# A change to a kernel

A Trainium2 kernel in Tile. Each change is traced through the code before it is run; then its result is given, and at the end why.

## The inputs

From the reference program:

~~~python
D_MODEL = 1024
BATCH = 1
SEQ = 256
DEPTH = 1
ATT_Q_HEADS = 8
ATT_KV_HEADS = 2
ATT_HEAD_DIM = 64
WINDOW = 128
ATT_BLOCK = 128
GLA_HEADS = 4
GLA_DK = 64
GLA_DV = 128
GLA_GATE_RANK = 16
GLA_GATE_NORMALIZER = 16.0
GLA_CHUNK = 64
N_EXPERTS = 32
TOP_K = 4
D_EXPERT = 1024
SWIGLU_LIMIT = 7.0
SWIGLU_ALPHA = 1.702
MOE_BLOCK = 128
NORM_EPS = 1e-6
ATT_WIDTH = ATT_Q_HEADS * ATT_HEAD_DIM
ATT_KV_WIDTH = ATT_KV_HEADS * ATT_HEAD_DIM
GLA_K_WIDTH = GLA_HEADS * GLA_DK
GLA_V_WIDTH = GLA_HEADS * GLA_DV
MIX_WIDTH = ATT_WIDTH + GLA_V_WIDTH
IN_SPLITS = (ATT_WIDTH, ATT_KV_WIDTH, ATT_KV_WIDTH, GLA_K_WIDTH, GLA_K_WIDTH, GLA_V_WIDTH, GLA_V_WIDTH, GLA_GATE_RANK)
IN_WIDTH = 2 * ATT_WIDTH + 2 * ATT_KV_WIDTH + 2 * GLA_K_WIDTH + 2 * GLA_V_WIDTH + GLA_GATE_RANK - ATT_WIDTH
D_FF = 2816
A_HEADS = 8
A_HEAD_DIM = 64
A_WIDTH = A_HEADS * A_HEAD_DIM
MOBA_BLOCK = 256
MOBA_TOPK = 3
Q_CHUNK = 64
G_GROUPS = 8
G_CHUNK = 128
G_WIDTH = 512
G_GROUP_DIM = G_WIDTH // G_GROUPS
def setup_inputs(seed=0):
    out = dict(first_inputs(seed))
    for name, value in second_inputs(seed + 1).items():
        if name != "x":
            out[name + "_2"] = value
    return out
def setup_inputs(seed=0):
    import zlib
    import numpy as np
    out = dict(_drawn_inputs(seed))
    spreads = {}
    factors = {'g_post_mix': 4.626,
     'g_post_ffn': 8.0,
     'g_gla_norm': 2.715,
     'sinks': 4.359,
     'b_router': 3.606,
     'b_mlp1': 7.807,
     'b_mlp2': 8.0,
     'ffn1_norm_2': 2.792,
     'mix_norm_2': 2.812,
     'gmlp_ln_g_2': 8.0,
     'gmlp_ln_b_2': 45.82,
     'gmlp_b_s_2': 3.798,
     'b_gate_2': 8.0,
     'ffn2_norm_2': 3.149}
    for name, (base, spread) in spreads.items():
        noise = np.random.default_rng([zlib.crc32(name.encode()), seed]).standard_normal(out[name].shape)
        drawn = base * np.exp(spread * noise) if base else spread * noise
        out[name] = __import__('jax').numpy.asarray(drawn.astype(out[name].dtype))
    for name, factor in factors.items():
        out[name] = (out[name] * factor).astype(out[name].dtype)
    return out
~~~

## The kernel

This version passes the check below. Parts that the changes do not touch are left out, as marked.

~~~python
from contextlib import ExitStack
import numpy as np
import concourse.bass as bass
import concourse.tile as tile
from concourse import mybir
from concourse.bass import ds
from concourse._compat import with_exitstack
F32 = mybir.dt.float32
F32R = mybir.dt.float32r
BF16 = mybir.dt.bfloat16
I32 = mybir.dt.int32
U32 = mybir.dt.uint32
AF = mybir.ActivationFunctionType
OP = mybir.AluOpType
# ... lines 15 to 40 left out
def body(ctx: ExitStack, tc: tile.TileContext, I, out, dbg=None, n_experts=NE):
# ... lines 42 to 46 left out
    const = ctx.enter_context(tc.tile_pool(name="const", bufs=1))
# ... lines 48 to 61 left out
    FC = S4.enter_context(tc.tile_pool(name="first", bufs=1, side="right"))
# ... lines 63 to 68 left out
    def wps(name):
        if len(banks) == 1:
            return banks["w"].tile([128, 512], F32, name=name, tag="w")
        tags = banks["tags"]
        tags.append(tags.pop(0))
        return banks["w"].tile([128, 512], F32, name=name, tag=tags[-1], bufs=1)
# ... lines 75 to 85 left out
    def load_more():
        while state["loaded"] < len(chunks) and slots:
            i = state["loaded"]
            s = slots.pop(0)
            if i >= s[2]:
                continue
# ... lines 92 to 97 left out
            for _ in range(small_at.get(i, 0)):
                if small:
                    nc.sync.dma_start(*small.pop(0))
    def raw(key):
        return tiles[where[key]]
    def done(key):
        slots.append(slot_of[where[key]])
        load_more()
# ... lines 106 to 116 left out
    def add_ada(i, k):
        add(("ada", i, k), (flat(2048), w_ada[k * 128:(k + 1) * 128, i * 2048:(i + 1) * 2048]))
# ... lines 119 to 204 left out
    ones = const.tile([128, 128], F32, name="ones")
# ... lines 206 to 208 left out
    nc.vector.memset(ones, 1.0)
    nc.vector.memset(avg, 1.0 / D)
    pat = [[1, 128]]
    nc.gpsimd.affine_select(ident, ones, pat, OP.is_equal, 0.0, base=0, channel_multiplier=-1)
    nc.gpsimd.affine_select(upper, ones, pat, OP.is_ge, 0.0, base=0, channel_multiplier=-1)
# ... lines 214 to 253 left out
    def split(pool, src, shape, name, tag, bufs, hi_view=None):
        hi = pool.tile(shape, F32R, name=name + "h", tag=tag + "h", bufs=bufs)
        lo = pool.tile(shape, F32R, name=name + "l", tag=tag + "l", bufs=bufs)
        nc.scalar.activation(hi, src, AF.Copy)
        nc.vector.tensor_tensor(lo, src, hi.bitcast(F32), op=OP.subtract)
        return hi, lo
    def mm3(ps, wl, xl, nk, first=True, k0=0):
        (wh, wo), (xh, xo) = wl, xl
        for k in range(nk):
            for a, b in ((wh(k), xh[:, k0 + k, :]), (wh(k), xo[:, k0 + k, :]), (wo(k), xh[:, k0 + k, :])):
                nc.tensor.matmul(ps, a, b, start=first, stop=False, skip_group_check=True)
                first = False
# ... lines 266 to 280 left out
    def rsqrt_of(pool, ss, n, scale):
# ... lines 282 to 284 left out
        nc.scalar.activation(y, ss, AF.Sqrt, scale=scale, bias=eps_t[:, 0:1])
        nc.vector.tensor_scalar(v, ss, scale, EPS, op0=OP.mult, op1=OP.add)
# ... lines 287 to 295 left out
    class Rstd:
# ... lines 297 to 299 left out
        def add(self, c, square):
# ... lines 301 to 303 left out
            nc.tensor.matmul(self.p[32 * g:32 * g + 32, :T], avg, square, start=(c < 4), stop=(c >= 4),
                             tile_position=(0, 32 * g), skip_group_check=True)
# ... lines 306 to 326 left out
        def rows_sb(self):
            rs = self.pool.tile([128, T], F32, name="rs", tag="rs", bufs=1)
            nc.scalar.activation(rs, self.rows(), AF.Copy)
            return rs
    def down3(banks, w, xh, xl, first):
        wh, wl = w
        for c in range(KD):
            o = banks[c // 2][:, (c % 2) * 256:(c % 2) * 256 + 256]
            cs = slice(c * 128, (c + 1) * 128)
            f = first and c % 2 == 0
# ... lines 337 to 342 left out
    class Units:
# ... lines 344 to 349 left out
        def high_to(self, n):
            while self.highs < min(n, len(self.items)):
# ... lines 352 to 356 left out
                else:
                    both = self.pool.tile([128, 2048], F32R, name="u", tag=f"{self.tag}{self.highs % self.bufs}", bufs=1)
                    hi, self.low_of[self.highs] = both[:, 0:1024], both[:, 1024:2048]
                nc.scalar.activation(hi if spec is None else spec(hi), view(raw(key)), AF.Copy)
                self.got[self.highs] = hi
                self.highs += 1
        def emit_to(self, n):
            while self.lows < min(n, len(self.items)):
# ... lines 365 to 372 left out
                nc.vector.tensor_tensor(vl, view(raw(key)), vh.bitcast(F32), op=OP.subtract)
                self.got[self.lows] = (hi, lo)
                self.lows += 1
                if last:
                    done(key)
        def get(self, i):
            self.high_to(i + 1 + self.ahead + self.high)
            self.emit_to(i + 1 + self.ahead)
            return self.got.pop(i)
# ... lines 382 to 404 left out
    class Normed:
# ... lines 406 to 410 left out
        def high(self, c0, c1, x=None):
            for c in range(c0, c1):
                nc.scalar.activation(self.hi[:, c, :], self.x[:, c, :] if x is None else x[:, c - c0, :], AF.Copy,
                                     scale=self.gain(c))
# ... lines 415 to 424 left out
    class Pipe:
        def __init__(self):
            self.steps = []
        def start(self, g):
            if next(g, self) is not self:
                self.steps.append(g)
        def tick(self):
            self.steps = [g for g in self.steps if next(g, self) is not self]
        def drain(self):
            while self.steps:
                self.tick()
    class Attention:
        def __init__(self, pool, bank, qT, kT, v, mask, scale, sink, hi, lo):
            self.pool, self.bank, self.qT, self.kT, self.v, self.mask = pool, bank, qT, kT, v, mask
            self.scale, self.sink, self.hi, self.lo = scale, sink, hi, lo
        def step(self, i):
# ... lines 441 to 458 left out
            if self.sink is None:
                nc.vector.scalar_tensor_tensor(nm, m, -1.0, self.scale[:, :, None].to_broadcast([128, 2, 2]),
# ... lines 461 to 465 left out
                nc.vector.tensor_scalar(nm, m, -1.0, None, op0=OP.mult)
            yield
            if self.sink is not None:
                nc.scalar.activation(es, es, AF.Exp)
            for h, b, sl in parts:
                nc.scalar.activation(S[:, h, sl], ps[h][:, sl], AF.Exp, bias=nm[:, b, h:h + 1],
                                     scale=0.125 if self.scale is None else self.scale[:, b:b + 1],
                                     accum_out=l[:, b, h:h + 1])
            yield
            if self.sink is not None:
                nc.vector.tensor_tensor(l, l, es, op=OP.add)
            nc.vector.reciprocal(rl, l)
            yield
            for h, b, sl in parts:
                nc.scalar.activation(S[:, h, sl], S[:, h, sl], AF.Copy, scale=rl[:, b, h:h + 1])
            yield
            PT = pool.tile([128, 2, 3, 128], F32, name="PT", tag="PT", bufs=1)
            for h in range(2):
                pt = wps("ptp")
                for s in range(3):
                    transpose(pt[:, s * 128:(s + 1) * 128], S[:, h, s * 128:(s + 1) * 128])
                nc.scalar.activation(PT[:, h], pt[:, :384].rearrange("p (s q) -> p s q", s=3), AF.Copy)
            yield
            po = self.bank("pvo")
            for b in range(2):
                for s in range(2):
                    o = po[64 * s:64 * s + 64, :]
                    v = self.v(i, s, b)
                    if b == 0:
                        nc.tensor.matmul(o[:, 0:256], v, PT[:, s, 0:2, :], start=True, stop=False, skip_group_check=True)
                    else:
                        nc.tensor.matmul(o[:, 128:256], v, PT[:, s, 2, :], start=False, stop=True,
                                         skip_group_check=True)
            yield
            nc.scalar.activation(self.hi[:, i, :], po[:, :T], AF.Copy)
            nc.vector.tensor_tensor(self.lo[:, i, :], po[:, :T], self.hi[:, i, :].bitcast(F32), op=OP.subtract)
    def gain_row(dst, i):
        for q in range(2):
            p = wps("gp")
            for c in range(4):
                nc.tensor.matmul(p[:, c * 128:(c + 1) * 128], gs[:, i, 4 * q + c:4 * q + c + 1].to_broadcast([128, 128]),
                                 ident, start=(c == 0), stop=(c == 3), skip_group_check=True)
            yield
            nc.scalar.activation(dst[q], p, AF.Copy)
    modT = const.tile([128, 48], F32, name="modT")
    vT = const.tile([128, 128], F32, name="vT")
    gs = const.tile([128, 4, 8], F32, name="gs")
    lbias = const.tile([128, NE], F32, name="lbias")
    xT = xpool.tile([128, KD, T], F32, name="xT", tag="xb")
    def whole(j):
        return lambda t: t.rearrange("p (k n) -> p k n", n=256)[:, :, j * 128:(j + 1) * 128]
    def k128(t):
        return t.rearrange("p (k n) -> p k n", n=128)
    def k264(t):
        return t.rearrange("p (k s n) -> p k s n", s=2, n=64)
    with ExitStack() as ph:
        P = ph.enter_context(tc.tile_pool(name="pre", bufs=1, side="right"))
        pipe = Pipe()
        mixh = P.tile([128, 8, T], F32R, name="mixh")
        mixl = P.tile([128, 8, T], F32R, name="mixl")
        S0 = ph.enter_context(ExitStack())
        h1h = h1.tile([128, KD, T], F32R, name="h1h")
        h1l = h1.tile([128, KD, T], F32R, name="h1l")
        sq = E.tile([128, KD, T], F32, name="sq")
        p = acc("cp")
        nc.tensor.transpose(p[:, 0:32], cvec, ident[0:32, 0:32])
        cT = P.tile([128, 8], F32, name="cT")
        nc.vector.tensor_copy(cT, p[:, 0:8])
        ce = P.tile([128, 8], F32, name="ce")
        nc.scalar.activation(ce, cT, AF.Sigmoid)
        cpad = P.tile([128, KD, 32], F32, name="cpad")
        nc.vector.memset(cpad, 0.0)
        nc.vector.tensor_tensor(cpad[:, :, 0], cT, ce, op=OP.mult)
        ps = [wps("xp") for _ in range(4)]
        for b in range(2):
            for c in range(KD):
                transpose(ps[c // 2][:, (c % 2) * 256 + b * 128:(c % 2) * 256 + b * 128 + 128],
                          x_tok[:, b, c * 128:(c + 1) * 128])
        for q in range(4):
            v = ps[q].rearrange("p (a t) -> p a t", a=2)
# ... lines 546 to 551 stand in the diff
            p = modp[i]
            for k in ks:
                w = raw(("ada", i, k))
                for g in range(4):
                    nc.tensor.matmul(p[32 * g:32 * g + 32, :], cpad[:, k, :], w[:, g * 512:(g + 1) * 512],
                                     start=(k == 0), stop=(k == KD - 1), tile_position=(0, 32 * g))
                done(("ada", i, k))
        def modulated(i):
            ms = P.tile([128, 512], F32, name="ms", tag="ms", bufs=1)
            nc.vector.tensor_copy(ms, modp.pop(i))
            yield
            pt = wps("modt")
            for b in range(4):
                transpose(pt[:, b * 128:(b + 1) * 128], ms[:, b * 128:(b + 1) * 128])
            yield
            r0 = row["b_ada"] + 16 * i
            nc.vector.tensor_tensor(modT[:, 16 * i:16 * i + 16].rearrange("p (g b) -> p b g", g=4),
                                    pt.rearrange("p (b g r) -> p b g r", b=4, g=4)[:, :, :, 0],
                                    vT[:, r0:r0 + 16].rearrange("p (g b) -> p b g", g=4), op=OP.add)
        U = Units(Y, 3, 2)
        def k264(t):
            return t.rearrange("p (k s n) -> p k s n", s=2, n=64)
        for j in range(2):
            for a in range(2):
                U.plan(("q", j), (lambda a: lambda t: t.rearrange("p (k s h n) -> p k s h n", s=2, h=2, n=64)[:, :, :, a, :])(a),
                       a == 1, k264)
        for j in (2, 4, 3, 5, 6, 7, 8):
            for a in range(2):
                U.plan(("in", j), whole(a), a == 1, k128)
        st = Rstd(E, acc)
        modulate(0, range(0, 2))
        for c in range(KD):
            st.add(c, sq[:, c, :])
        st.part_out()
        modulate(0, range(2, 3))
        st.tokens()
        modulate(0, range(3, 4))
        rs = st.rows()
        xn = sq
        for c in range(0, KD, 2):
            nc.vector.tensor_tensor(xn[:, c:c + 2, :], xT[:, c:c + 2, :], rs[:, None, :].to_broadcast([128, 2, T]),
                                    op=OP.mult)
        slots.append((xpool, "xb", state["moe_start"]))
        load_more()
        p = acc("vp")
        transpose(p[:, 0:128], vecs)
        nc.vector.tensor_copy(vT, p[:, 0:128])
        modulate(0, range(4, KD))
        U.high_to(2)
        pipe.start(modulated(0))
        pipe.drain()
        dump("mod0", modT[:, 0:16])
        nc.vector.scalar_tensor_tensor(gs[:, 0, :], modT[:, 8:16], 1.0, vT[:, 0:8], op0=OP.add, op1=OP.mult)
        ts = {}
        for c in range(KD + 1):
            if c < KD:
                t = ts[c] = E.tile([128, T], F32, name="nt", tag="nt", bufs=3)
                if c % 2:
                    nc.scalar.activation(t, xn[:, c, :], AF.Identity, scale=gs[:, 0, c:c + 1], bias=modT[:, c:c + 1])
                else:
                    nc.vector.tensor_scalar(t, xn[:, c, :], gs[:, 0, c:c + 1], modT[:, c:c + 1], op0=OP.mult, op1=OP.add)
                nc.scalar.activation(h1h[:, c, :], t, AF.Copy)
            if c in (1, 6):
                U.emit_to(c // 6 + 1)
            if c:
                nc.vector.tensor_tensor(h1l[:, c - 1, :], ts.pop(c - 1), h1h[:, c - 1, :].bitcast(F32), op=OP.subtract)
        S2.close()
        Z = S0.enter_context(tc.tile_pool(name="att", bufs=1, side="right"))
        qT = P.tile([128, 4, T], F32, name="qT", tag="qT")
        kT = P.tile([128, T], F32, name="kT", tag="kT")
        gqT = P.tile([128, 2, T], F32, name="gqT", tag="gqT")
        gkT = P.tile([128, 2, T], F32, name="gkT", tag="gkT")
        av = P.tile([128, 2, 128], F32, name="av", tag="av")
        gv = P.tile([128, 2, 512], F32, name="gv", tag="gv")
        sgT = P.tile([128, 4, T], F32, name="sgT", tag="sgT")
        sinks = sink_b.rearrange("p (s i) -> p i s", s=2)
        bps = wps
        A = Attention(Z, acc, qT, lambda i: kT, lambda i, s, b: av[:, b, 64 * s:64 * s + 64], mask1_b, None,
                      lambda i: sinks[:, i, :], mixh[:, 0:4, :], mixl[:, 0:4, :])
        def to_tok(src, dst):
# ... lines 632 to 636 left out
        def logit_shift():
            p = bps("lb")
            for k in range(KD):
                nc.tensor.matmul(p[:, 0:NE], modT[:, 24 + k:25 + k].to_broadcast([128, 128]), w_rt[:, k, :],
                                 start=(k == 0), stop=(k == KD - 1))
            yield
            nc.vector.tensor_tensor(lbias, p[:, 0:NE], rout_b, op=OP.add)
# ... lines 644 to 675 left out
        def gla_gate():
            pg = bps("gap")
            for k in range(0, KD, 4):
                for j, h in enumerate((h1h, h1l)):
                    for g in range(4):
                        nc.tensor.matmul(pg[32 * g:32 * g + 32, :T], w_ga[:, k + g, :],
                                         h[:, k + g, :].bitcast(F32),
                                         start=(k + j == 0), stop=(k + j == 5), tile_position=(0, 32 * g),
# ... lines 684 to 745 left out
        def gla_keys(j):
# ... lines 747 to 752 left out
            nc.scalar.activation(late["kdt"][:, :, j, :], pk[:, :256].rearrange("p (b c) -> p b c", b=2), AF.Copy)
# ... lines 754 to 760 left out
                                     gv[r, n // 2, j * 256:(j + 1) * 256], start=(j == 0), stop=False,
                                     skip_group_check=True)
                yield
                for s in range(2):
                    d = slice(64 * s, 64 * s + 64)
                    for j in range(2):
                        o = sts[d, n, j, s * 128:(s + 1) * 128]
                        pv = pkv[d, j * 256 + s * 128:j * 256 + (s + 1) * 128]
                        if n == 0:
                            nc.vector.tensor_copy(o, pv)
                        else:
                            nc.vector.scalar_tensor_tensor(o, sts[d, n - 1, j, s * 128:(s + 1) * 128],
                                                           dec[d, 4 * j + n:4 * j + n + 1], pv, op0=OP.mult, op1=OP.add)
        def gla_out():
            o_sb = late["o"] = P.tile([128, 2, 4, 128], F32, name="o_sb", tag="qT")
            for b in range(2):
                po = bps("po")
                for h in range(4):
                    nc.tensor.matmul(po[:, h * 128:(h + 1) * 128], AT[:, h, b, :], gv[:, b, h * 128:(h + 1) * 128],
                                     start=(h == 0), stop=False, skip_group_check=True)
                for j in range(2):
                    for c in range(2):
                        n = 2 * b + c
                        if n == 0:
                            continue
                        nc.tensor.matmul(po[64 * c:64 * c + 64, j * 256:(j + 1) * 256], qe[:, j, n * 64:(n + 1) * 64],
                                         sts[:, n - 1, j, :], start=False, stop=False, skip_group_check=True)
                yield
                nc.scalar.activation(o_sb[:, b], po.rearrange("p (h v) -> p h v", h=4), AF.Copy)
                scr = Z.tile([128, 4, 128], F32, name="scr", tag="gexp", bufs=2)
                nc.scalar.activation(scr, po.rearrange("p (h v) -> p h v", h=4), AF.Square, scale=128.0 ** -0.5)
                nc.vector.tensor_reduce(ss[:, b * 4:b * 4 + 4], scr, axis=AX.X, op=OP.add)
            nc.vector.tensor_scalar(ss, ss, EPS, None, op0=OP.add)
            r = rsqrt(Z, ss, 8, "gr")
            for h in range(4):
                for b in range(2):
                    nc.vector.scalar_tensor_tensor(o_sb[:, b, h, :], o_sb[:, b, h, :], r[:, b * 4 + h:b * 4 + h + 1],
                                                   glan_b, op0=OP.mult, op1=OP.mult)
                if h % 2 == 0:
                    yield
        def gla_end(h):
            pt = bps("ot")
            for b in range(2):
                transpose(pt[:, b * 128:(b + 1) * 128], late["o"][:, b, h, :])
            yield
            of = Z.tile([128, T], F32, name="of", tag=("ks", "kd", "qs", "bT")[h])
            nc.vector.scalar_tensor_tensor(of, pt[:, :T], 0.5, sgT[:, h, :], op0=OP.mult, op1=OP.mult)
            nc.scalar.activation(mixh[:, 4 + h, :], of, AF.Copy)
            yield
            nc.vector.tensor_tensor(mixl[:, 4 + h, :], of, mixh[:, 4 + h, :].bitcast(F32), op=OP.subtract)
        gs1 = []
        def gain_rows():
            nc.vector.tensor_tensor(gs[:, 1, :], modT[:, 16:24], vT[:, 8:16], op=OP.mult)
            yield
            gs1.extend(P.tile([128, 512], F32, name="gs1", tag=t) for t in ("gqT", "gkT"))
            yield from gain_row(gs1, 1)
        def gains():
            nc.vector.scalar_tensor_tensor(gs[:, 2, :], modT[:, 32:40], 1.0, vT[:, 16:24], op0=OP.add, op1=OP.mult)
            nc.vector.tensor_tensor(gs[:, 3, :], modT[:, 40:48], vT[:, 24:32], op=OP.mult)
            nc.vector.tensor_tensor(w_rt, w_rt, gs[:, 2, :][:, :, None].to_broadcast([128, KD, NE]), op=OP.mult)
            yield
        def both(*steps):
            for g in steps:
                yield from g
        start = {
            0: [first_biases],
            1: [gla_gate],
            5: [lambda: A.step(0)],
            7: [lambda: A.step(1)],
            9: [lambda: A.step(2), gla_scale],
            11: [lambda: A.step(3)],
            12: [lambda: gla_keys(0)],
            13: [lambda: gla_keys(1), lambda: gla_scores(0)],
            14: [lambda: gla_scores(1)],
            15: [lambda: gla_scores(2), gla_states],
            16: [lambda: gla_scores(3)],
            17: [gla_out],
        }
        modulations = {3: 1, 5: 2, 7: 2, 9: 2, 11: 2, 13: 2, 15: 2, 17: 3}
        left = [(i, k) for i in (1, 2) for k in range(KD)]
# ... lines 841 to 849 stand in the diff
            mm3(ps[:, :T], pair(w), (h1h, h1l), KD)
            pipe.tick()
            z = ps[:, :T]
            if u < 4:
                nc.scalar.activation(qT[:, u, :], z, AF.Copy)
            elif u == 4:
                nc.scalar.activation(kT, z, AF.Copy)
            elif u == 5 or 10 <= u < 14:
                tmp = Y.tile([128, T], F32, name="vtmp", tag="vtmp", bufs=2)
                nc.scalar.activation(tmp, z, AF.Copy)
                pipe.start(later(to_tok(tmp, av if u == 5 else gv[:, :, (u - 10) * 128:(u - 9) * 128])))
            elif u < 8:
                nc.scalar.activation(gkT[:, u - 6, :], z, AF.Copy)
            elif u < 10:
                nc.scalar.activation(gqT[:, u - 8, :], z, AF.Copy, scale=0.125)
            else:
                i = u - 14
                nc.scalar.activation(sgT[:, i, :], z, AF.Tanh, scale=0.5)
                nc.vector.scalar_tensor_tensor(sgT[:, i, :], sgT[:, i, :], 1.0, z, op0=OP.add, op1=OP.mult)
            for g in start.get(u, ()):
                pipe.start(g())
            modulate_some(modulations.get(u, 0))
        S1.close()
        more_slots(rst, "ringb", NB, state["moe_end"])
        Y = rst.enter_context(tc.tile_pool(name="ringc", bufs=1))
        U = Units(Y, NC, 1, tag="ringc")
        for j in range(4):
            rows2(U, ("out", j))
        pipe.tick()
        parts = ((0, 0), (1, 0), (0, 1), (1, 1))
        y_ps = [acc("y") for _ in parts]
        def out_k(k, w, n):
            b, h = parts[n]
            t, cs = slice(b * 128, (b + 1) * 128), slice(h * 512, (h + 1) * 512)
            for i, (x, v) in enumerate(((mixh, w[0]), (mixl, w[0]), (mixh, w[1]))):
                nc.tensor.matmul(y_ps[n], x[:, k, t], v[:, cs], start=(k + i == 0), stop=(k + i == 9),
                                 skip_group_check=True)
        for k in range(6):
            if k == 4:
                pipe.drain()
                S0.close()
                more_slots(rst, "ringd", ND, state["moe_end"])
                dump("mixT", mixh.bitcast(F32))
                load_table(AF.Sqrt)
            w = U.get(k)
            for n in range(4):
                out_k(k, w, n)
            pipe.tick()
# ... lines 898 to 903 stand in the diff
            b, h = parts[n]
            sq = P.tile([128, 512], F32, name="sq1", tag="ms", bufs=1)
            nc.scalar.activation(sq, x, AF.Square, accum_out=ssum[:, i, h, b:b + 1])
        def gained(n):
            nc.vector.tensor_tensor(ys[n], y_ps[n], gs1[parts[n][1]], op=OP.mult)
        for n, (b, h) in enumerate(parts):
            for k in (6, 7):
                out_k(k, w[k - 6], n)
            squares(0, y_ps[n], n)
            if n == 3:
                r = token_rstd(P, 0)
            else:
                gained(n)
        slots.extend((Y, f"ringc{i}", state["moe_end"]) for i in range(NC))
        load_more()
        for n, (b, h) in enumerate(parts):
            xv = x_tok[:, b, h * 512:(h + 1) * 512]
            if n == 2:
                gained(3)
            nc.vector.scalar_tensor_tensor(xv, ys[n], r[:, b:b + 1], xv, op0=OP.mult, op1=OP.add)
            squares(1, xv, n)
    S4.close()
    def vcol(name):
        return lambda c: vT[:, row[name] + c:row[name] + c + 1]
    order = {}
    seq1, seq2 = [], []
    def plan_block():
        def reg(name):
            order[name] = len(U.items)
        def plan_ffn(n, seq):
            for f in range(NF):
                seq.append(("gu", f))
                if f == 2:
                    seq.append(("d", 0))
                if f > 1 and (n == 1 or f < NF - 2):
                    seq.append(("d", f - 1))
            seq.extend(("d", f) for f in range(NF - 1 if n == 1 else NF - 3, NF))
            for kind, f in seq:
                p, a = divmod(f, 2)
                if kind == "gu":
                    for s in ("g", "u"):
                        reg((s, n, f))
                        U.plan((s, n, p), whole(a), a == 1, k128)
                else:
                    reg(("d", n, f))
                    U.plan(("d", n, p), (lambda a: lambda t: t[:, a * 1024:(a + 1) * 1024])(a), a == 1)
        plan_ffn(1, seq1)
        for s, js in (("in2", IN2), ("gate", range(8))):
            for j in js:
                for a in range(2):
                    reg((s, j, a))
                    U.plan((s, j), whole(a), a == 1, k128)
        for j in range(2):
            for a in range(2):
                for s in ("ba", "bg"):
                    reg((s, j, a))
                    U.plan((s, j), (lambda a: lambda t: t.rearrange("p (k n) -> p k n", n=512)[:, :, a * 256:(a + 1) * 256])(a),
                           a == 1, lambda t: t.rearrange("p (k n) -> p k n", n=256))
        for j in range(4):
            for a in range(2):
                reg(("out2", j, a))
                U.plan(("out2", j), whole(a), a == 1, k128)
        plan_ffn(2, seq2)
    def swiglu(F, n, xn, seq, down, each=None, y=None):
        sp = {}
        gups = {}
        st = Stats(B, acc) if y is None else Rstd(B, acc, y)
        known = 1 if y is None else 2
        rs = None
        def act(f, halves=((0, 2),)):
            gu = F.tile([128, 2, T], F32, name="gu", tag="gu", bufs=2)
            s = F.tile([128, T], F32, name="fs", tag="fs", bufs=2)
            for a0, a1 in halves:
                p = gups[f][a0][:, a0 * T:a1 * T].rearrange("p (a t) -> p a t", t=T)
                nc.vector.tensor_tensor(gu[:, a0:a1, :], p,
                                        rs[:, None, :].to_broadcast([128, a1 - a0, T]), op=OP.mult)
                if a0 == 0:
                    nc.scalar.activation(s, gu[:, 0, :], AF.Sigmoid)
                    nc.vector.tensor_tensor(s, gu[:, 0, :], s, op=OP.mult)
                if a1 == 1:
                    yield
# ... lines 985 to 987 left out
        for kind, f in seq:
            if kind == "gu":
                last = f == NF - 1
                gups[f] = [acc("gu") if y is not None and f < 2 else wps("gu")] * 2
                if last:
                    gups[f] = gups[f][0], wps("gu")
                mm3(gups[f][0][:, 0:T], pair(U.get(order[("g", n, f)])), xn.pair, KD)
# ... lines 995 to 1005 left out
                mm3(gups[f][1][:, T:2 * T], pair(U.get(order[("u", n, f)])), xn.pair, KD, first=last)
# ... lines 1007 to 1014 left out
    def ffn1(x, xn, x_out, gain, y):
        dps = []
        def down(f, sp):
            if not dps:
                dps.extend(acc("dn") for _ in range(4))
            down3(dps, U.get(order[("d", 1, f)]), *sp, f == 0)
# ... lines 1021 to 1032 left out
    with ExitStack() as ph:
# ... lines 1034 to 1046 left out
        def gather_rows(sel, w, between=None):
            ps = []
            for q in range(2):
                p = wps("xrp")
                if q == 0:
# ... lines 1052 to 1059 left out
                    first = p
                else:
                    for n, pn in ((0, p), (1, first)):
# ... lines 1063 to 1067 left out
                    ps += [p, first]
            return ps
        def gather_out(ps, w):
            xr = []
            for q in range(2):
                xr.append(P.tile([128, 512], F32, name="xr", tag="yl" if q else "yh", bufs=1))
                nc.scalar.activation(xr[q][0:w, :], ps[1 + q][0:w, :], AF.Copy, scale=ps[0][0:w, :])
            return ps[1:], xr
        def gather_half(ps, q, w, xgs):
# ... lines 1077 to 1079 left out
            for i, xg in enumerate(xgs):
                for c in range(4):
                    k = 4 * q + c
                    at = p[:, c * w + i * CAP:c * w + (i + 1) * CAP]
                    if c < 2:
                        nc.scalar.activation(xg[:, k, :], at, AF.Identity, scale=gs[:, 2, k:k + 1],
                                             bias=modT[:, 24 + k:25 + k])
                    elif c == 2:
# ... lines 1088 to 1093 left out
        def gather_few(sel, w, xg):
# ... lines 1095 to 1099 left out
            p = wps("xrp")
            for b in range(2):
                for x in (x_hi, x_lo):
                    for g in range(n):
                        nc.tensor.matmul(p[w * g:w * g + w, 0:m], ys[:, b], x[:, b, g * m:(g + 1) * m].bitcast(F32),
                                         start=(b == 0 and x is x_hi), stop=(b == 1 and x is x_lo),
                                         skip_group_check=True, tile_position=(0, w * g))
            xr = P.tile([128, 512], F32, name="xr", tag="yh", bufs=1)
            nc.scalar.activation(xr[:, 0:m], p[:, 0:m], AF.Copy)
            m //= 128
            qs = [p, wps("xrt")]
# ... lines 1111 to 1113 left out
            for c in range(m):
# ... lines 1115 to 1120 left out
                else:
                    for g in range(n):
                        k = m * g + c
                        nc.scalar.activation(xg[:, k, :], at[:, g], AF.Identity, scale=gs[:, 2, k:k + 1],
# ... lines 1125 to 1135 left out
        nc.gpsimd.affine_select(strict, ones, pat, OP.is_gt, 0.0, base=0, channel_multiplier=-1)
# ... lines 1137 to 1144 left out
        pl = wps("pl")
        for h in range(2):
# ... lines 1147 to 1150 left out
            nc.scalar.activation(x1[:, 4 * h:4 * h + 2, :], pts[2 * h].rearrange("p (a t) -> p a t", a=2), AF.Copy)
# ... lines 1152 to 1154 left out
        for c in range(KD):
            g = c % 4
            nc.tensor.matmul(pl[32 * g:32 * g + 32, :T], w_rt[:, c, :], x1[:, c, :], start=(c < 4), stop=(c >= 4),
                             tile_position=(0, 32 * g), skip_group_check=True)
        lpart = P.tile([128, T], F32, name="lpart", tag="og")
        nc.scalar.activation(lpart, pl[:, :T], AF.Copy)
        pl = wps("pl2")
# ... lines 1162 to 1166 left out
        for p in o_ps:
            nc.tensor.matmul(p, oh3[96:128, 0:1].to_broadcast([32, 128]), b13[96:128, 0:512], start=True, stop=False,
                             skip_group_check=True, tile_position=(96, 0))
# ... lines 1170 to 1172 left out
        def up_start(us, w, e):
            for u, i, c in blocks(us, w):
                nc.tensor.matmul(u, oh3[:, e:e + 1].to_broadcast([128, w]), b13[:, i * 512:(i + 1) * 512], start=True,
                                 stop=False, skip_group_check=True, tile_position=(0, c))
# ... lines 1177 to 1182 left out
        for h in range(2):
            for b in range(2):
                cs = slice(h * 512, (h + 1) * 512)
                nc.scalar.activation(x_hi[:, b, cs], x_tok[:, b, cs], AF.Copy)
# ... lines 1187 to 1203 left out
        for b in range(2):
            with nc.allow_low_precision(reason="zeros and ones"):
                nc.vector.tensor_reduce(M[:, b, :], oh[:, b].rearrange("p k e -> p e k"), axis=AX.X, op=OP.add)
        pp = wps("pp")
# ... lines 1208 to 1250 left out
        def slots_of(e, sel, w, pm):
            for b in range(2):
                for c in range(128 // w):
                    nc.tensor.matmul(pm[w * c:w * c + w, 0:2], sel[:, b, :].bitcast(F32), gt2[:, b, e, :],
                                     start=(b == 0), stop=(b == 1), skip_group_check=True, tile_position=(0, w * c))
# ... lines 1256 to 1258 left out
        def glu(us, a_sb, rs=(0,)):
            for r in rs:
# ... lines 1261 to 1266 left out
                nc.scalar.activation(s, g, AF.Sigmoid, scale=1.702)
# ... lines 1268 to 1270 left out
        def turn(a_sb, rs, aT, pt):
            for r in rs:
                for h in range(2):
                    transpose(pt[:, (2 * r + h) * 128:(2 * r + h + 1) * 128], a_sb[:, r, h * 128:(h + 1) * 128])
                nc.scalar.activation(aT[:, r * 256:(r + 1) * 256], pt[:, r * 256:(r + 1) * 256], AF.Copy)
        def down_q(yp, w, wt, q, aT, part=None):
# ... lines 1277 to 1279 left out
            for h in range(2):
                a = aT[:, (2 * r + h) * 128 + c * w:(2 * r + h) * 128 + (c + 1) * w]
                for d in range(n):
                    o = h * D + d * m
                    if part is not None:
                        if o // 512 != part:
                            continue
                        o %= 512
                    nc.tensor.matmul(yp[w * d:w * d + w, 0:m], a, wt[:, o:o + m],
                                     start=(q + h == 0), stop=(q + h == 4), skip_group_check=True,
                                     tile_position=(0, w * d))
        def rows_out(yp, w, tg):
# ... lines 1292 to 1294 left out
            nc.scalar.activation(yh, yp[:, 0:m], AF.Copy, scale=tg[:, 1:2])
# ... lines 1296 to 1300 left out
        def spread(rows, w, sg, by_bank=False):
            n = 128 // w
            for g in range(n // 2):
# ... lines 1304 to 1308 left out
                for y, b, dh in steps:
                    p = slice(w * dh, w * dh + w)
                    nc.tensor.matmul(o_part(b, dh, n), sg[p, b * 128:(b + 1) * 128], y[p, :], start=False,
                                     stop=False, skip_group_check=True, tile_position=(w * dh, 0))
# ... lines 1313 to 1317 left out
        def next_slots(e, q, done):
            nc.vector.tensor_scalar(q[:, :, e:e + 1], q[:, :, e:e + 1], -float(done), None, op0=OP.add)
            sel = select(lambda b: q[:, b, e:e + 1][:, :, None], 1, MORE, "selx", 1)[:, :, 0]
            pm = wps("pm")
# ... lines 1322 to 1324 left out
        def further(e, ax):
# ... lines 1326 to 1335 left out
            us = [wps("v")]
            up_start(us, MORE, e)
            for k in range(KD):
                for u, i, c in blocks(us, MORE):
                    nc.tensor.matmul(u, xgx[:, k, :], load(("m1", e, k), i), start=False, stop=(k == KD - 1),
                                     skip_group_check=True, tile_position=(0, c))
            glu(us, ax)
            aTx = P.tile([128, 256], F32, name="aTx", tag="s", bufs=1)
            turn(ax, (0,), aTx, wps("apt"))
            yp = wps("yp")
# ... lines 1346 to 1359 left out
        for e in range(n_experts):
# ... lines 1361 to 1366 left out
            def up(i, ks, us=us, xg=xg, e=e, j=j):
                for k in ks:
                    for u, n, c in blocks(us, CAP)[2 * i:2 * i + 2]:
                        nc.tensor.matmul(u, xg[j][:, k, :], raw(("m1", e, k))[:, n * 512:(n + 1) * 512],
                                         start=False, stop=(k == KD - 1), skip_group_check=True, tile_position=(0, c))
# ... lines 1372 to 1378 left out
            def up_more(ks, e=e):
                vs = [wps("v")]
                if 0 in ks:
                    up_start(vs, MORE, e)
                for k in ks:
                    for u, n, c in blocks(vs, MORE):
                        nc.tensor.matmul(u, xgx[:, k, :], raw(("m1", e, k))[:, n * 512:(n + 1) * 512], start=(k == 4),
                                         stop=(k % 4 == 3), skip_group_check=True, tile_position=(0, c))
                return vs[0]
            vx = P.tile([128, 512], F32, name="vx", tag="aT", bufs=1)
            with tc.If(more > 0):
                next_slots(e, q1, CAP)
                nc.scalar.activation(vx, up_more(range(4)), AF.Copy)
            done(("m1", e, 0))
            for k in range(1, 4):
                up(0, (k,))
                up(1, (k,))
                done(("m1", e, k))
# ... lines 1397 to 1409 left out
            if e == n_experts - 1:
                for k in range(4, KD):
                    up(0, (k,))
                    up(1, (k,))
                    done(("m1", e, k))
# ... lines 1415 to 1418 left out
            else:
# ... lines 1420 to 1425 left out
                for k in range(4, KD):
                    up(1, (k,))
                    done(("m1", e, k))
            if e == min(BIAS_AT, n_experts - 1):
# ... lines 1430 to 1432 left out
                pt = wps("gtp")
                for b in range(2):
                    transpose(pt[:, b * 128:(b + 1) * 128], gd[:, b].rearrange("p g e -> p (g e)"))
                nc.scalar.activation(gT, pt[:, :T], AF.Copy)
                dump("gT", gT[0:32, :])
                for g in range(2):
                    if g:
                        between()
                    for b in range(2):
                        for q in (g, g + 2):
                            r = slice(32 * q, 32 * q + 32)
                            nc.tensor.matmul(o_part(b, q, 4), gT[r, b * 128:(b + 1) * 128], b2[r, :], start=False,
                                             stop=False, skip_group_check=True, tile_position=(32 * q, 0))
# ... lines 1446 to 1450 left out
            pt = wps("apt")
# ... lines 1452 to 1457 left out
            with tc.If(more > 0):
                aTx = P.tile([128, 256], F32, name="aTx", tag="s", bufs=1)
                turn(ax, (0,), aTx, wps("apt"))
                yx = wps("yp")
                for q in range(4):
                    down_q(yx, MORE, raw(("m2", e, q)), q, aTx)
            banks["tags"] = tags
            yp = wps("yp")
            for q in range(4):
                down_q(yp, CAP, raw(("m2", e, q)), q, aT)
                done(("m2", e, q))
# ... lines 1469 to 1491 left out
        pts = [wps("x2t").rearrange("p (a t) -> p a t", a=2) for _ in range(4)]
# ... lines 1493 to 1521 left out
        for q in range(4):
# ... lines 1523 to 1525 left out
            else:
                nc.scalar.activation(x, pts[q], AF.Copy)
# ... lines 1528 to 1543 left out
    pipe = Pipe()
    with ExitStack() as mx:
# ... lines 1546 to 1570 left out
        def turned(src, dst, scale=None):
            for a in range(2):
# ... lines 1573 to 1577 left out
                if scale is None:
                    nc.scalar.activation(d, pt[:, :256].rearrange("p (b c) -> p b c", b=2), AF.Copy)
                else:
                    for b in range(2):
                        nc.scalar.activation(d[:, b, :], pt[:, b * 128:(b + 1) * 128], AF.Copy, scale=scale[:, b:b + 1])
        def gelu2(ps, rs, dst, j):
# ... lines 1584 to 1589 left out
            nc.scalar.activation(t, t, AF.Tanh, scale=0.7978845608028654 * 0.044715)
# ... lines 1591 to 1596 left out
        def values2(ps, dst):
            d = W3.tile([128, 2, T], F32, name="vt2", tag="vt2", bufs=1)
            nc.scalar.activation(d, ps, AF.Copy)
            yield
            yield from turned(d, dst, st.r.y)
        def spatial_weights(ws, wT):
            for q in range(2):
# ... lines 1604 to 1606 left out
                nc.scalar.activation(wT[:, q * 4:q * 4 + 4, :], pt.rearrange("p (g i) -> p g i", g=4), AF.Copy)
# ... lines 1608 to 1626 left out
        def spatial(i):
# ... lines 1628 to 1640 left out
            nc.scalar.activation(gmh[:, i, :], t, AF.Copy)
# ... lines 1642 to 1646 left out
        for n, j in enumerate(IN2):
            ps = wps("z2")
            for a in range(2):
                mm3(ps[:, a * T:(a + 1) * T], pair(U.get(order[("in2", j, a)])), xn.pair, KD, first=(a == 0))
                pipe.tick()
# ... lines 1652 to 1655 left out
                elif 2 * n + a == 1:
# ... lines 1657 to 1659 left out
                elif 2 * n + a == 2:
# ... lines 1661 to 1665 left out
            while rs is not None and held:
                k, z = held.pop(0)
                i = 2 * (k % 2)
                if k < 2:
                    nc.scalar.activation(q2[:, i:i + 2, :], z, AF.Copy)
                elif k < 4:
                    nc.vector.tensor_tensor(k2[:, i:i + 2, :], z, rs[:, None, :].to_broadcast([128, 2, T]), op=OP.mult)
                elif k < 6:
                    pipe.start(values2(z, v2[:, :, i * 128:(i + 2) * 128]))
                else:
                    pipe.start(gelu2(z, rs, None if k < 8 else vg[:, :, i * 128:(i + 2) * 128], i))
            if n == 4:
                pipe.start(spatial_weights(ws, wT))
            if n == NORM_AT:
                pipe.start(layer_norm())
        A = Attention(W3, acc, q2, lambda i: k2[:, i, :], lambda i, s, b: v2[:, b, 128 * i + 64 * s:128 * i + 64 * s + 64],
                      mask2_b, y8, None, ath, atl)
        for j in range(8):
            ps = wps("gt")
            for a in range(2):
                mm3(ps[:, a * T:(a + 1) * T], pair(U.get(order[("gate", j, a)])), xn.pair, KD, first=(a == 0))
                pipe.tick()
                c = 2 * j + a
                if c < 4:
                    pipe.start(spatial(c))
                if c in (2, 5, 8, 11):
                    pipe.start(A.step(c // 3))
# ... lines 1693 to 1695 left out
            for a in range(2):
                nc.scalar.activation(g[:, a, :], g[:, a, :], AF.Tanh, scale=0.5, bias=hb[:, 2 * j + a:2 * j + a + 1])
        pipe.drain()
# ... lines 1699 to 1705 left out
        def merged(c, ps):
# ... lines 1707 to 1710 left out
            nc.scalar.activation(mgh[:, c, :], g[:, 0, :], AF.Copy)
            yield
            nc.vector.tensor_tensor(mgl[:, c, :], g[:, 0, :], mgh[:, c, :].bitcast(F32), op=OP.subtract)
        for j in range(2):
            for a in range(2):
                ua, ug = (U.get(order[(s, j, a)]) for s in ("ba", "bg"))
                for o in range(2):
                    ps = wps("br")
                    mm3(ps[:, 0:T], pair(ua, 256, o * 128), (ath, atl), 4)
                    mm3(ps[:, T:2 * T], pair(ug, 256, o * 128), (gmh, gml), 4, first=False)
                    pipe.tick()
                    pipe.start(merged(j * 4 + a * 2 + o, ps))
        pipe.drain()
        x4 = xpool.tile([128, KD, T], F32, name="x4", tag="xb")
        xn = Normed(B, x4, vcol("ffn2_norm_2"))
        for j in range(4):
            for a in range(2):
                c = 2 * j + a
                ps = wps("o2")
                mm3(ps[:, :T], pair(U.get(order[("out2", j, a)])), (mgh, mgl), KD)
# ... lines 1731 to 1742 left out
    def turn_x4(f):
# ... lines 1744 to 1748 left out
        elif f < 5:
            b, h, cs = part(f - 1)
            pt = wps("x4t")
            for c in range(4):
                transpose(pt[:, c * 128:(c + 1) * 128], x4[:, 4 * h + c, b * 128:(b + 1) * 128])
            nc.scalar.activation(x5[:, b, cs], pt, AF.Copy)
        elif f == NF - 1:
# ... lines 1756 to 1762 left out
    def down2(f, sp):
        if f == 0:
            dps.extend(acc("dn") for _ in parts)
        w = U.get(order[("d", 2, f)])
# ... lines 1767 to 1774 left out
    def sums(n):
# ... lines 1776 to 1783 left out
    def mean_square(b):
        s5, v, y, a = (F.tile([128, 1], F32, name=f"s5{i}", tag=f"s5{i}", bufs=2) for i in range(4))
        nc.vector.tensor_tensor(s5, ssum[:, 0, 0, b:b + 1], ssum[:, 0, 1, b:b + 1], op=OP.add)
        nc.scalar.activation(y, s5, AF.Sqrt, scale=1.0 / D, bias=eps_t[:, 0:1])
# ... lines 1788 to 1798 left out
    def scaled(n, r, queue):
# ... lines 1800 to 1803 left out
        elif n == 1:
            nc.vector.tensor_scalar(o, o, r, None, op0=OP.mult)
        else:
            nc.scalar.activation(o, o, AF.Copy, scale=r)
        queue.dma_start(out[0, b * 128:(b + 1) * 128, cs], o)
    for n, i in ((0, 0), (1, 0), (0, 1), (1, 1), (2, 0), (2, 1), (3, 0), (3, 1)):
        down_part(n, *held[i])
        if i:
            sums(n)
            if n == 2:
                first = mean_square(0)
            if n < 3:
                gained(n)
    r = factor(*first)
# ... lines 1818 to 1844 left out
~~~

## The check

Each version is built for the chip and then run in the instruction-level simulator with its race detector on. The run must end, and the outputs must be finite and agree with the reference within bounds. A version can fail by a data race, a semaphore race, a deadlock, NaN or inf, wrong values, a read of memory that it has not written, or a refusal by the build. The simulator fills memory that was never written with NaN and refuses most reads of bytes that still belong to an earlier tile. Tile gives a tile its slot at its first write; tiles of one tag take their slots in the order in which the code first writes them, while other ready work may be reordered; a deadlock over slots is found when the kernel is built.

## Change 1, to the kernel above

~~~diff
--- before.py
+++ after.py
@@ -546,6 +546,28 @@
             nc.vector.tensor_copy(xT[:, 2 * q:2 * q + 2, :], v)
             nc.scalar.activation(sq[:, 2 * q:2 * q + 2, :], v, AF.Square)
         modp = {}
+        sums = {}
+        def modulate_rows(i, k):
+            t = raw(("ada", i, k))
+            if k < 2:
+                first = sums.get(i)
+                sums[i] = t
+            if k == 0:
+                nc.scalar.activation(t, t, AF.Copy, scale=cpad[:, 0, 0:1])
+            elif k == 1:
+                nc.scalar.activation(t, t, AF.Copy, scale=cpad[:, k, 0:1])
+                nc.gpsimd.tensor_tensor(sums[i], t, first, op=OP.add)
+                done(("ada", i, 0))
+            else:
+                nc.scalar.activation(t, t, AF.Copy, scale=cpad[:, k, 0:1])
+                nc.gpsimd.tensor_tensor(sums[i], sums[i], t, op=OP.add)
+                done(("ada", i, k))
+        def modulate_sums(i):
+            modp[i] = wps("modp")
+            for g in range(4):
+                nc.tensor.matmul(modp[i][32 * g:32 * g + 32, :], ones[:, 0:32], sums[i][:, g * 512:(g + 1) * 512],
+                                 start=True, stop=True, tile_position=(0, 32 * g))
+            done(("ada", i, 1))
         def modulate(i, ks):
             if 0 in ks:
                 modp[i] = acc("modp")
@@ -841,9 +863,12 @@
         def modulate_some(n):
             for _ in range(n):
                 i, k = left.pop(0)
+                if i == 2:
+                    modulate_rows(i, k)
+                    continue
                 modulate(i, (k,))
                 if k == KD - 1:
-                    pipe.start(both(modulated(1), logit_shift(), gain_rows()) if i == 1 else both(modulated(2), gains()))
+                    pipe.start(both(modulated(1), logit_shift(), gain_rows()))
         for u in range(18):
             ps = wps("proj")
             w = U.get(u)
@@ -898,6 +923,9 @@
             if k == 2:
                 for h in range(4):
                     pipe.start(gla_end(h))
+            if k == 4:
+                modulate_sums(2)
+                pipe.start(both(modulated(2), gains()))
         w = U.get(6), U.get(7)
         ys = [t[:, i, :] for t in (P.tile([128, 2, 512], F32, name="ys", tag=n) for n in ("gv", "qT")) for i in range(2)]
         def squares(i, x, n):
~~~

### Trace

1. The diff, hunk by hunk.
- Hunk 1 adds `sums`, `modulate_rows` (scales raw ring tiles in place on ScalarE, adds them on GpSimd, moves the `done` calls) and `modulate_sums` (one `wps("modp")` bank, four matmuls, `done(("ada", i, 1))`).
- Hunk 2 routes `i == 2` in `modulate_some` to `modulate_rows` and drops the start of `both(modulated(2), gains())` from the `k == KD - 1` branch.
- Hunk 3 adds, at the end of iteration `k == 4` of `for k in range(6)`, `modulate_sums(2)` and the start of `both(modulated(2), gains())`.

2. Arithmetic of `modulate_rows`, by hand.
- k=0: `first` is None, `sums[2]` = t0, and t0 is scaled by `cpad[:, 0, 0:1]`. No `done`.
- k=1: `first` = t0, `sums[2]` = t1. t1 is scaled, then t1 = t1 + t0, then `done(("ada", 2, 0))`.
- k=2: t2 is scaled, t1 = t1 + t2, `done(("ada", 2, 2))`.
- k=7: t1 = t1 + t7, `done(("ada", 2, 7))`.
Each chunk is [128, 2048], and partition p of chunk k is row 128k + p of `w_ada`. `cpad[:, k, 0]` holds the matching conditioning value, written by the product `cT * ce`. The scale is a [128, 1] pointer, which the Trainium skill's ScalarE page allows. The sum over k followed by the sum over partitions equals the old contraction.

3. Does each chunk get consumed before the sum? `modulations` totals 1 + 2·6 + 3 = 16, and `left` has 16 entries. u=3 takes (1,0); u=5, 7, 9 take (1,1) to (1,6); u=11 takes (1,7) and (2,0); u=13 takes (2,1), (2,2); u=15 takes (2,3), (2,4); u=17 takes (2,5), (2,6), (2,7). All eight rows are issued before the output loop. That closes.

4. Engines and memories. The GpSimd adds have SBUF operands only, so the Trainium skill's rule that GpSimd cannot access PSUM is kept. Tile orders ScalarE scale, GpSimd add and the next DMA into a released slot by tile accesses. An add reading and writing t1 at identical addresses has the same element order on both sides. No race is seen.

5. `modulate_sums`. `ones[:, 0:32]` is [128, 32], written by `memset(ones, 1.0)`. The moving slice is [128, 512] and the output [32, 512] fills one 2 KiB bank in quadrant g. All four groups have `start=True, stop=True` in different quadrants of one bank, so their cleared regions are disjoint. All 32 rows of a quadrant now hold the sum, where earlier only the first did; `modulated` reads `[:, :, :, 0]` after the transpose, so the first row is taken. The values are the same up to fp32 rounding.

6. Slot holding. t1 stays out of `slots` from u=13 to the output loop. Could a chunk needed by `U.get(14)` to `U.get(17)`, or by output units 0 to 4, fail to load? The lines defining the initial ring count and `more_slots` are left out. One 8 KiB slot fewer is available, the other seven slots return, and `ringb` adds NB slots after `S1.close()`. No printed line shows a cycle: the release depends on matmuls whose input is already produced. This stays a small unresolved risk.

7. The moved generator. `Pipe.start` runs `next` once; each `tick` runs one more step. `modulated(2)` has these segments:
- segment 1: `nc.vector.tensor_copy(ms, modp.pop(i))`, up to the first `yield`;
- segment 2: `pt = wps("modt")` with four transposes, up to the second `yield`;
- segment 3: the add that writes `modT[:, 32:48]`. `yield from` then falls into `gains()`, which writes `gs[:, 2, :]`, `gs[:, 3, :]` and scales `w_rt`.
So start plus two ticks are required.

8. How many ticks follow the start? Iteration k=4 runs `pipe.drain()` at its top, then `U.get(4)`, `out_k`, `pipe.tick()`, and only then the new start: segment 1. Iteration k=5 reaches one `pipe.tick()`: segment 2. The loop ends. Does something after it advance the pipe? The following printed lines are `w = U.get(6), U.get(7)`, `ys`, `squares`, `gained`, the two `for n` loops with `slots.extend` and `load_more()` between them, then `S4.close()`. None ticks or drains. `Attention` and `Pipe` are not involved again until `pipe = Pipe()` before `with ExitStack() as mx`, which discards the old object. The old start at u=17 was followed by a tick before the output loop, by ticks at k = 0 to 3 and by the drain at k=4, so segment 3 used to run there.

9. Could a left-out line drain it? `token_rstd`, called inside this block, and lines 1034 to 1046 are not printed. The old pipe was already empty after the drain at k=4, so nothing in the printed code required a later one. The verdict rests on the printed lines.

10. What reads the missing bytes? `gs` and `modT` are `const` tiles, each partly written: `gs[:, 0, :]` and `gs[:, 1, :]` exist, and `modT[:, 0:32]` exists. `gather_half` uses `scale=gs[:, 2, k:k + 1]` with `bias=modT[:, 24 + k:25 + k]`; the bias columns 24 to 31 are written, the scale is not. `gather_few` uses the same gain. `w_rt` stays unscaled, so the router logits are finite and wrong, and expert selection changes. The gathered rows `xg` are then multiplied by bytes of `gs` that nobody wrote. In the simulator those bytes are NaN, so `xg` and the expert matmuls become NaN.

11. Kind of failure. `gs` owns its slot through earlier writes, and `const` was opened first, so its bytes do not belong to an earlier tile. A tile-level check would find a writer. The fill therefore shows as NaN in the gathered activations; a report as a read of never-written memory is the near alternative.

12. Weighing. The arithmetic, engines and PSUM use of the new sums close. Slot pressure is possible but unsupported. The missing third step of `modulated(2)` holds on every schedule, since it is fixed at trace time. The forecast is a failure by NaN, from the unwritten `gs[:, 2, :]`.

Verdict before the run: it produces NaN or inf (chance of passing: 7 in 100).

### Result

The version read memory that it had not written, or went out of bounds.

~~~text
RuntimeError: Attempt to read data for sbuf tensor gs_191 (id: 48) accessed memory that's uninitialized
~~~

## Trying a fix

Step 8 found it: `both(modulated(2), gains())` never reaches its third segment. The read of uninitialized `gs_191` is step 10's reader meeting the unwritten `gs[:, 2, :]`. The repair must finish the generator before the first read of what its last part writes; draining after the output loop does that.

~~~diff
--- before.py
+++ after.py
@@ -927,4 +927,5 @@
                 modulate_sums(2)
                 pipe.start(both(modulated(2), gains()))
+        pipe.drain()
         w = U.get(6), U.get(7)
         ys = [t[:, i, :] for t in (P.tile([128, 2, 512], F32, name="ys", tag=n) for n in ("gv", "qT")) for i in range(2)]
~~~

The drain runs the add into `modT[:, 32:48]` and all of `gains()`, so both remaining gain rows and the scaled `w_rt` exist before the experts read them. It allocates no tile: `ms` and the `modt` bank were already taken in the failing build. The risk left is a fault later in the run that the stop at `gs` hid, such as a value error from the new sums; the arithmetic speaks against that. Chance of passing: 88 in 100.

The patched version passed the check.

The pass confirms that finishing the generator supplies what the experts read, and that no hidden fault failed the check; the patched version was not run on a chip. The patch cures the fault and keeps the whole change. The message names `gs` but neither its columns nor the reading line; that the refused read is step 10's is inferred from the printed code, since left-out lines may read `gs` too.

## Why change 1 failed

The deciding rule comes from the code of `Pipe`: a generator emits only the parts that `start`, `tick` or `drain` advance it through, and dropping the pipe emits nothing more. Before the change, the start at u = 17 stood ahead of the drain at k = 4, which finished the generator whatever the tick count. By the code a chip would be harmed too: it would scale rows with leftover bytes and route with an unscaled `w_rt` (not run).

The trace in hindsight. Step 8 decided the case, but the predicted symptom was wrong.

Step 10, "`xg` and the expert matmuls become NaN", is false: the simulator refused the read of `gs` as uninitialized. Step 11, "The fill therefore shows as NaN in the gathered activations", is false for the same reason; its near alternative is what happened. Step 12 repeats it in "a failure by NaN".

Step 6 left slot pressure open with the ring sizes left out. The patched version passes with the same held chunk, so under the check it causes no deadlock. Step 9 left open the body of `token_rstd` and lines 1034 to 1046, which are not printed; the message agrees with its reading that none of them drains the pipe. The pass also supports steps 2 to 5, in the simulator only.

To carry over. When the start of a multi-step generator is moved later, count its yields against the ticks and drains that still follow, and find the first reader of what its last part writes.
